# A change to a kernel

A Trainium2 kernel in raw Bass. Each change is traced through the code before it is run; then its result is given, and at the end why.

## The inputs

From the reference program:

~~~python
D_MODEL = 1024
BATCH = 1
SEQ = 512
DEPTH = 2
A_HEADS = 8
A_HEAD_DIM = 64
A_V_DIM = 2 * A_HEAD_DIM
A_WIDTH = A_HEADS * A_V_DIM
B_HEADS = 8
B_QK_DIM = 64
B_V_DIM = 128
B_WIDTH = B_HEADS * B_V_DIM
CONV_WIDTH = 4
CHUNK = 64
Q_BLOCK = 128
ROPE_THETA = 10000.0
EPS = 1e-6
NEG_INIT = -1e30
SPLITS = (
    A_HEADS * 2 * A_HEAD_DIM,
    A_HEADS * 2 * A_HEAD_DIM,
    A_WIDTH,
    A_WIDTH,
    2 * B_HEADS * B_QK_DIM,
    B_WIDTH,
    B_HEADS,
    B_HEADS,
    B_WIDTH,
    B_WIDTH,
    D_MODEL,
    D_MODEL,
)
D_IN = sum(SPLITS)
RET_HEADS = 4
RET_QK_DIM = 128
RET_V_DIM = 256
RET_CHUNK = 128
SB_HEADS = 8
SB_HEAD_DIM = 128
SB_BLOCK = 128
D_FF = 4 * D_MODEL
ROPE_BASE = 10000.0
NORM_EPS = 1e-6
GN_EPS = 1e-5
RET_QK = RET_HEADS * RET_QK_DIM
RET_V = RET_HEADS * RET_V_DIM
SB_W = SB_HEADS * SB_HEAD_DIM
IN_SIZES = (RET_QK, RET_QK, RET_V, RET_V, SB_W, SB_W, SB_W, D_MODEL, D_MODEL)
D_IN_2 = RET_QK * 2 + RET_V * 2 + SB_W * 3 + D_MODEL * 2
def setup_inputs(seed=0):
    out = dict(first_inputs(seed))
    for name, value in second_inputs(seed + 1).items():
        if name != "x":
            out[name + "_2"] = value
    return out
def setup_inputs(seed=0):
    import zlib
    import numpy as np
    out = dict(_drawn_inputs(seed))
    spreads = {}
    factors = {'q_norm_g': 6.205,
     'k_norm_g': 5.398,
     'attn_norm_g': 3.233,
     'conv_b': 5.672,
     'igate_b': 64.0,
     'mlstm_norm_g': 7.953,
     'g_mix_2': 2.984,
     'g_final_2': 7.397,
     'g_mlp_2': 3.921}
    for name, (base, spread) in spreads.items():
        noise = np.random.default_rng([zlib.crc32(name.encode()), seed]).standard_normal(out[name].shape)
        drawn = base * np.exp(spread * noise) if base else spread * noise
        out[name] = __import__('jax').numpy.asarray(drawn.astype(out[name].dtype))
    for name, factor in factors.items():
        out[name] = (out[name] * factor).astype(out[name].dtype)
    return out
~~~

## The kernel

This version passes the check below. Parts that the changes do not touch are left out, as marked.

~~~python
import math
from contextlib import ExitStack, contextmanager
import numpy as np
import concourse.bass as bass
from concourse import mybir
F32 = mybir.dt.float32
F32R = mybir.dt.float32r
BF16 = mybir.dt.bfloat16
I32 = mybir.dt.int32
ACT = mybir.ActivationFunctionType
ALU = mybir.AluOpType
AX_X = mybir.AxisListType.X
P = 128
# ... lines 14 to 17 left out
TB = S // P
# ... lines 19 to 34 left out
RING = 4
# ... lines 36 to 41 left out
C_IDENT = 0
C_MQ = 128
C_MS = 256
C_MX = 768
C_GRP = 896
# ... lines 47 to 54 left out
def constant_arrays():
    c = np.zeros((P, CST), np.float32)
    i = np.arange(P)
    c[:, C_IDENT:C_IDENT + P] = np.eye(P)
    c[:, C_MQ:C_MQ + P] = np.where(i[None, :] <= i[:, None], 0.0, BIG_NEG)
    key_major = np.where(i[:, None] <= i[None, :], 0.0, BIG_NEG)
    c[:, C_MS:C_MS + TB * P] = np.tile(key_major, (1, TB))
    c[:, C_MX:C_MX + P] = np.where(i[None, :] < i[:, None], 0.0, 1.0)
    c[:, C_GRP:C_GRP + P] = (i[:, None] // 64 == i[None, :] // 64)
# ... lines 64 to 78 left out
    return {
        "cst": c,
# ... lines 81 to 136 left out
    def put(self, name, shape, dt=F32):
        size = int(np.prod(shape[1:])) * (2 if dt == BF16 else 4)
        buf = self.nc.alloc_sbuf_tensor_at(name, shape, dt, offset=self.cursor)
        self.cursor += (size + 31) // 32 * 32
        assert self.cursor <= self.end, (name, self.cursor - self.end)
        return buf
class Memory:
    def __init__(self, nc, ctx):
# ... lines 145 to 149 left out
        o_b = o_a + 2 * tile
        o_w = o_b + 2 * tile
        o_u = o_w + 2 * RING * KT * P * 4
        o_rest = o_u + 3 * tile
        kts, kw = [P, KT, S], [P, RING, KT * P]
        place = Region(nc, o_x, o_h)
        self.x = place.put("x", kts)
        place = Region(nc, o_h, o_a)
        self.h_hi = place.put("h_hi", kts, F32R)
        self.h_lo = place.put("h_lo", kts, F32R)
        place = Region(nc, o_a, o_b)
        self.a_hi = place.put("a_hi", kts, F32R)
        self.a_lo = place.put("a_lo", kts, F32R)
        place = Region(nc, o_b, o_w)
        self.b_hi = place.put("b_hi", kts, F32R)
        self.b_lo = place.put("b_lo", kts, F32R)
        place = Region(nc, o_w, o_u)
        self.raw = place.put("raw", kw)
        self.w_hi = place.put("w_hi", kw, F32R)
        place = Region(nc, o_w, o_u)
        self.w_lo = place.put("w_lo", kw, F32R)
        place = Region(nc, o_u, o_rest)
        self.u_hi = place.put("u_hi", kts, F32R)
        self.u_lo = place.put("u_lo", kts, F32R)
        place = Region(nc, o_rest, nc.sbuf_top)
        self.ident = place.put("ident", [P, P])
        self.ones = place.put("ones", [P, P])
# ... lines 177 to 183 stand in the diff
        place.cursor -= TB * P * 2
        self.kept_row = place.put("kept_row", [P, TB * P], BF16)
        self.prm = place.put("prm", [P, 48])
        self.sm = place.put("sm", [P, 96])
        self.gcol = place.put("gcol", [P, B_HEADS, TB])
        self.ecol = place.put("ecol", [P, B_HEADS, TB])
        self.pcol = place.put("pcol", [P, 2, TB])
        end = place.cursor
        place = Region(nc, end, nc.sbuf_top)
        self.cos = place.put("cos", [P, S])
        self.sin = place.put("sin", [P, S])
        at_cos = place.cursor
        place = Region(nc, at_cos, nc.sbuf_top)
        self.negg = place.put("negg", [8, S])
        self.sqk_hi = place.put("sqk_hi", [P, S], F32R)
        place = Region(nc, at_cos, nc.sbuf_top)
        self.sig_a = place.put("sig_a", [P, S])
        self.sig_b = place.put("sig_b", [P, S])
        place = Region(nc, at_cos, nc.sbuf_top)
        self.om = place.put("om", [P, TRI])
        place = Region(nc, at_cos + TRI * 4, nc.sbuf_top)
        self.r_b = place.put("r_b", [P, S])
        place = Region(nc, o_w - S * 4, o_w)
        self.stk_lo = place.put("stk_lo", [P, S], F32R)
        place = Region(nc, o_u + 2 * tile + S * 4, o_rest)
        self.sqk_lo = place.put("sqk_lo", [P, S], F32R)
        self.ssq = place.put("ssq", [P, S])
        self.sq = place.put("sq", [P, S])
        place = Region(nc, o_u + tile, o_rest)
        self.sq_in = place.put("sq_in", kts)
        place = Region(nc, o_h, o_a)
        self.y = place.put("y", kts)
        place = Region(nc, o_a, o_b)
        self.cst = place.put("cst", [P, CST])
# ... lines 218 to 224 left out
        place = Region(nc, o_b, o_w)
        self.wif = place.put("wif", [P, KT, 40])
        self.wif_hi = place.put("wif_hi", [P, KT, 40], F32R)
        self.wif_lo = place.put("wif_lo", [P, KT, 40], F32R)
# ... lines 229 to 240 left out
        place = Region(nc, o_u, o_rest)
# ... lines 242 to 258 left out
        place = Region(nc, o_rest - 2 * S * 4, o_rest)
        self.sz = place.put("sz", [P, S])
        self.o_sb = place.put("o_sb", [P, TB, A_DV])
        place = Region(nc, o_u, o_rest)
# ... lines 263 to 279 left out
        place = Region(nc, o_u, o_rest)
# ... lines 281 to 300 left out
        place = Region(nc, low, o_rest)
        self.rq_cos = place.put("rq_cos", [P, S])
        self.rk_cos = place.put("rk_cos", [P, S])
        place = Region(nc, o_u + 4 * S * 4, o_rest)
        self.ro = place.put("ro", [P, TB, R_DV])
        place = Region(nc, o_u + 8 * S * 4, o_rest)
        self.left = place.put("left", [P, TRI])
        place = Region(nc, o_a, o_w)
        self.up_hi = place.put("up_hi", [P, 16, S], F32R)
        self.up_lo = place.put("up_lo", [P, 16, S], F32R)
        place = Region(nc, o_u, o_rest)
# ... lines 312 to 315 left out
        place = Region(nc, o_u, o_rest)
# ... lines 317 to 320 left out
        place = Region(nc, o_u + 4 * S * 4, o_rest)
# ... lines 322 to 330 left out
raw_in0 raw_in1 raw_in2 raw_in3 acc_free0 acc_free1 split out_ready out_done used w_step pv_done h_ready
misc_free sq_ready ss_done vT_ready vT_done qk_ready scores_done rows_begun score1_done a_ready p_ready turned
v_ready aT_ready on_ready oT_done wif_ready gates_done rows_ready erow_ready pe_step rowsT_done row_in
den_ready row_out bqk_ready bs_done bvT_ready bvT_done bw_ready bv_ready bpv_done bon_ready boT_done sk_ready
z_done svT_ready svT_done om_ready w_ready wT_done sw_hi_ready sw_ready sv_ready so_free so_done rvT_ready rvT_done rqk_ready
rs_done rw_ready rv_ready rpv_done ro_ready roT_done branch_a branch_b u_ready col_in ident_in masks_ready up_ready
act_step x_done gain_in h_hi_ready xsq_ready ssq_added ssq_ready ms_done r_ready scaled gates_scaled tables_scaled sums_read m_ready
up_squared up_hi_ready y_ready prm_in rstd_ready max_ready o_rstd_ready row_ln_ready
rows_m_ready bsig_ready pcol_ready e_ready b_rstd_ready gate_ready og_ready sA_ready sB_ready mask_in
# ... lines 340 to 345 left out
def program(nc, t, out):
    ctx = ExitStack()
    with ctx:
# ... lines 349 to 352 left out
        raw_in = [s[f"raw_in{i}"] for i in range(RING)]
# ... lines 354 to 374 left out
        def _(sp):
            at = Place(sp)
            def panel(w, l, n):
                slot = at.slot(RING)
                sp.wait_ge(s["used"], at.at("panel", 1))
# ... lines 380 to 441 left out
            for i in range(RING):
                sp.wait_ge(raw_in[i], at.at("panel", div=RING, times=16))
        @block.gpsimd
        def _(pool):
            at = Place(pool)
            def split_panel():
                slot = at.slot(RING)
                pool.wait_ge(raw_in[slot], at.at("panel", RING, div=RING, times=16))
                pool.sem_inc(s["w_step"], 1)
                for half in range(2):
# ... lines 452 to 455 left out
                    nc.gpsimd.tensor_tensor(m.w_lo[:, slot, w], m.raw[:, slot, w], m.w_hi[:, slot, w].bitcast(F32),
                                            ALU.subtract).then_inc(s["split"], 1)
                at.add("panel")
            with at.loop((DEPTH * (PANELS_L1 + PANELS_L2)) // RING, panel=RING):
                for _ in range(RING):
                    split_panel()
        @block.tensor
        def _(pe):
            at = Place(pe)
            pe.sem_inc(s["used"], 2)
            pe.sem_inc(s["pv_done"], 1)
            def product(dst, hi, lo, rhs_hi, rhs_lo, first, last, **more):
                nc.tensor.matmul(dst, hi, rhs_lo, start=first, stop=False, **more)
                nc.tensor.matmul(dst, lo, rhs_hi, start=False, stop=False, **more)
                return nc.tensor.matmul(dst, hi, rhs_hi, start=False, stop=last, **more)
            def gemm(x_hi, x_lo, ready=None, before=0, first=0, last=True):
                slot = at.slot(RING)
# ... lines 473 to 484 left out
                mm.then_inc(s["used"], 1)
# ... lines 486 to 498 left out
            def turn4(dst, src):
                for b in range(TB):
                    mm = nc.tensor.transpose(dst[:, b * P:b * P + P], src(b), m.ident[:])
                return mm
            def group_sum(which, ahead):
# ... lines 504 to 506 left out
                if which == 1:
                    nc.tensor.matmul(misc[:], m.grp_r[:], m.sqk_lo[:], start=True, stop=False)
                    mm = nc.tensor.matmul(misc[:], m.grp_r[:], m.sqk_hi[:], start=False, stop=True)
                else:
                    for b in range(TB):
                        mm = nc.tensor.matmul((misc if ahead else first_sums)[:, 2 * b:2 * b + 2],
                                              m.sq_q[:, b * P:b * P + P], m.grp_r[:, 0:P:64].bitcast(F32),
# ... lines 514 to 539 left out
            def weight_turns(g):
                pe.wait_ge(s["a_ready"], at.at("a", times=TB) + (1, 2, 4)[g])
                start = QOFF[groups[g][0]]
                for qb in groups[g]:
                    for sb in range(qb + 1):
                        o = QOFF[qb] + sb * P
                        mm = nc.tensor.transpose(turn[g][:, o - start:o - start + P], m.p0[:, o:o + P], m.ident[:])
# ... lines 547 to 565 left out
            def gate_rows(tiles):
                if tiles[0] == 0:
                    pe.wait_ge(s["wif_ready"], at.at("layer", 1))
                    misc_bank()
                for k in tiles:
                    mm = product(misc[0:40, :], m.wif_hi[:, k], m.wif_lo[:, k], m.h_hi[:, k], m.h_lo[:, k],
                                 k == 0, k == KT - 1)
                if tiles[-1] == KT - 1:
                    mm.then_inc(s["gates_done"], 1)
            def row_turns():
# ... lines 576 to 578 left out
                for i, row in enumerate((m.grow, m.floor)):
                    for b in range(TB):
                        mm = nc.tensor.transpose(rows_turned[:, (i * TB + b) * 8:(i * TB + b) * 8 + 8],
                                                 row[:, b * P:b * P + P], m.ident[0:8, 0:8])
# ... lines 583 to 635 left out
            def stick_turns(a):
                pe.wait_ge(s["w_ready"], at.at("r", times=2) + (a + 1))
                for sb in (0, 1, 3, 2):
                    for qb in range(sb, TB):
                        o = ZOFF[qb] + sb * P
                        mm = nc.tensor.transpose(st[sb][:, (qb - sb) * P:(qb - sb) * P + P], m.om[:, o:o + P],
                                                 m.ident[:])
# ... lines 643 to 678 left out
                if half == 0:
                    pe.wait_ge(s["ro_ready"], at.at("r", 1))
                    misc_bank()
                turn4((misc, m.bank[2])[half], lambda b: m.ro[:, b, half * P:half * P + P]).then_inc(s["roT_done"], 1)
            def merge():
                with at.loop(KT, panel=4, acc=4):
                    h_gemm()
                    h_gemm()
                    pe.wait_ge(s["branch_a"], at.at("merge", 1, times=KT))
                    gemm(m.a_hi, m.a_lo)
                    pe.wait_ge(s["branch_b"], at.at("merge", 1, times=KT))
                    gemm(m.b_hi, m.b_lo)
                at.add("merge")
            def project_merged():
                for n in range(KT):
                    if n == 0:
                        gemm(m.u_hi, m.u_lo, "u_ready", at.at("merge", -1, times=KT) + 1)
                    else:
                        gemm(m.u_hi, m.u_lo)
            def project_up():
                for n in range(KT):
                    for j in range(2):
                        if n == 0:
                            gemm(m.up_hi, m.up_lo, "up_ready", at.at("half", times=16) + 2, first=KT * j, last=j == 1)
                        else:
                            gemm(m.up_hi, m.up_lo, first=KT * j, last=j == 1)
                at.add("half")
# ... lines 706 to 718 stand in the diff
                gate_rows(range(0, 6))
                value_turns(0)
                gate_rows(range(6, KT))
                with at.loop(A_HEADS - 1, panel=4, acc=4, a=1, misc=4):
                    scores()
                    h_gemm()
                    h_gemm()
                    group_sum(0, 1)
                    for g in range(len(groups)):
                        weight_turns(g)
                    h_gemm()
                    group_sum(1, 1)
                    for g in range(len(groups)):
                        values(g)
                    value_turns(1)
                    h_gemm()
                    output_turns()
                    at.add("a")
                scores()
                h_gemm()
                h_gemm()
                h_gemm()
                for g in range(len(groups)):
                    weight_turns(g)
                h_gemm()
                for g in range(len(groups)):
                    values(g)
# ... lines 746 to 822 left out
        def _(act):
            at = Place(act)
            activation = nc.scalar.activation
            def own(ins):
                ins.then_inc(s["act_step"], at.add("own"))
                act.wait_ge(s["act_step"], at.at("own"))
# ... lines 829 to 832 left out
            def panel_done(scaled=True):
# ... lines 834 to 836 left out
                else:
                    act.wait_ge(s["used"], at.at("panel", RING + 1))
# ... lines 839 to 846 left out
            def high_part(hi, ready, scale):
                c = panel_done()
                activation(hi[:], acc[c][:], ACT.Copy, scale=scale).then_inc(ready, 1)
            def copy_out(dst, ready):
                c = panel_done()
                own(activation(dst[:], acc[c][:], ACT.Copy))
                act.sem_inc(acc_free[c], 1)
                act.sem_inc(ready, 1)
            def inv_sqrt(dst, src, scale, eps, ready):
                own(activation(dst, src, ACT.Ln, bias=eps, scale=scale))
                activation(dst, dst, ACT.Exp, scale=-0.5).then_inc(ready, 1)
            def norm():
                for n in range(KT):
                    act.wait_ge(s["x_done"], at.at("norm", times=KT) + (n + 1))
                    if n == 0:
                        act.wait_ge(s["gain_in"], at.at("norm", 1, times=16))
                    activation(m.h_hi[:, n], m.x[:, n], ACT.Copy, scale=m.g_col[:, n:n + 1]).then_inc(s["h_hi_ready"], 1)
                    if n > 1:
                        act.wait_ge(s["ssq_added"], at.at("norm", times=KT) + n)
                    activation((m.sq if n else m.ssq)[:], m.x[:, n], ACT.Square).then_inc(s["xsq_ready"], 1)
                at.add("norm")
            def root_row():
                act.wait_ge(s["ms_done"], at.at("norm"))
                own(activation(m.r_b[:], misc[:], ACT.Ln, bias=m.col[:, 2:3], scale=1.0 / D))
                act.sem_inc(s["misc_free"], 1)
                activation(m.r_b[:], m.r_b[:], ACT.Exp, scale=-0.5).then_inc(s["r_ready"], 1)
            def gain_load(gain):
                act.dma_start(m.g_col[:], gain).then_inc(s["gain_in"], 16)
            def sine_tables():
                act.wait_ge(s["angT_done"], 1)
                activation(m.sin[:], angles_turned[:], ACT.Sin, scale=m.col[:, 1:2])
                own(activation(m.cos[:], angles_turned[:], ACT.Abs))
                activation(m.cos[:], m.cos[:], ACT.Sin, bias=m.col[:, 5:6], scale=-1.0).then_inc(s["sin_ready"], 1)
            def norm_of_input():
                act.wait_ge(s["gain_in"], 16)
                for n in range(KT):
                    act.wait_ge(x_in[n], 16)
                    activation(m.h_hi[:, n], m.x[:, n], ACT.Copy, scale=m.g_col[:, n:n + 1]).then_inc(s["h_hi_ready"], 1)
                for n in range(KT):
                    activation(m.sq_in[:, n], m.x[:, n], ACT.Square).then_inc(s["xsq_ready"], 1)
# ... lines 887 to 892 stand in the diff
            def layer_parameters(l):
                for dst, src in ((m.prm[:, 0:PRM_IN], of_layer("prm", l)),
                                 (m.prm[:, LAM_INIT:LAM_INIT + 1], t["lam_init"][bass.ds(l, 1)].to_broadcast([P, 1])),
                                 (m.lqk[:].rearrange("p a b -> p (a b)"),
                                  t["lambda_qk"][bass.ds(l, 1)].to_broadcast([P, 4 * A_DH])),
                                 (m.wif[:], of_layer("w_gates", l))):
                    act.dma_start(dst, src).then_inc(s["prm_in"], 16)
            def lambda_exponents():
                act.wait_ge(s["lam_sum"], at.at("layer", 1))
                activation(m.sm[:, 10:12], m.sm[:, 8:10], ACT.Exp).then_inc(s["lam_exp"], 1)
            def rotate_halves(dst, src, ready, half):
                for g in range(P // half):
                    act.dma_start(dst[half * g:half * g + half],
                                  src[half * (g ^ 1):half * (g ^ 1) + half]).then_inc(ready, 16)
            def qk_out(which, dst, sq_buf):
                c = panel_done()
                if which == 1:
                    activation(m.sqk_hi[:], acc[c][:], ACT.Square)
                    activation(sq_buf[:], acc[c][:], ACT.Square).then_inc(s["sqk_squared"], 1)
                else:
                    activation(sq_buf[:], acc[c][:], ACT.Square).then_inc(s["sq_ready"], 1)
                own(activation(dst[:], acc[c][:], ACT.Copy, scale=m.prm[:, G_QK + which:G_QK + which + 1]))
                act.sem_inc(s["qk_copied"], 1)
            def group_rstd(which, sq_buf, ahead, turn):
                act.wait_ge(s["ss_done"], at.at("a", ahead, times=2) + turn)
                if which == 1:
                    own(activation(sq_buf[:], misc[:], ACT.Ln, bias=m.col[:, 2:3], scale=1.0 / A_DH))
                    act.sem_inc(s["misc_free"], 1)
                    activation(sq_buf[:], sq_buf[:], ACT.Exp, scale=-0.5).then_inc(s["rstd_ready"], 1)
                else:
# ... lines 923 to 927 left out
                    activation(rows, rows, ACT.Copy, scale=-(A_DH ** -0.5)).then_inc(s["rstd_ready"], 1)
            def values_out(ahead):
                act.wait_ge(s["vT_done"], at.at("a", ahead + 1))
                own(activation(m.v[:].rearrange("p b e -> p (b e)"), (misc if ahead else pv)[:], ACT.Copy))
# ... lines 932 to 943 left out
            def turned_out(g):
                act.wait_ge(s["turned"], at.at("a", times=len(groups)) + (g + 1))
                o = QOFF[groups[g][0]]
                activation(m.p1[:, o:o + turn[g].shape[-1]], turn[g], ACT.Copy).then_inc(s["aT_ready"], 1)
# ... lines 948 to 954 left out
            def sigmoid_out(dst, ready, free):
                c = panel_done()
                ins = activation(dst[:], acc[c][:], ACT.Sigmoid)
# ... lines 958 to 963 left out
            def gate_rows():
                act.wait_ge(s["gates_scaled"], at.at("layer", 1))
                own(activation(m.irow[:], misc[0:8, :], ACT.Identity, bias=m.prm[0:8, BIASES:BIASES + 1]))
                own(activation(m.frow[:], misc[32:40, :], ACT.Identity, bias=m.prm[32:40, BIASES:BIASES + 1]))
                act.sem_inc(s["misc_free"], 1)
# ... lines 969 to 978 left out
            def m_sigmoid(src, dst, ready_src):
                act.wait_ge(ready_src, at.at("pair", 1))
                activation(dst[:], src[:], ACT.Sigmoid).then_inc(s["bsig_ready"], 1)
# ... lines 982 to 991 left out
            def m_values_out(a):
                act.wait_ge(s["bvT_done"], at.at("pair", times=2) + (a + 1))
                own(activation(m.va[a][:, :, 0:B_DV], misc[:].rearrange("p (b e) -> p b e", e=P), ACT.Copy))
# ... lines 995 to 1011 left out
            def stick_weights_high(a):
                for i, (o, n) in enumerate(ST_BANKS):
                    act.wait_ge(s["wT_done"], at.at("r", times=6) + (3 * a + i + 1))
                    activation(m.sw_hi[:, o:o + n], m.bank[2 + i][:, 0:n], ACT.Copy).then_inc(s["sw_hi_ready"], 1)
            def s_values_out(a):
                act.wait_ge(s["svT_done"], at.at("r", times=2) + (a + 1))
                activation(m.sv_hi[:].rearrange("p b e -> p (b e)"), misc[:], ACT.Copy).then_inc(s["sv_hi_ready"], 1)
            def r_weights_high():
                for i, (o, n) in enumerate(ST_BANKS):
                    act.wait_ge(s["rom_ready"], at.at("r", times=3) + (i + 1))
                    activation(m.sw_hi[:, o:o + n], m.om[:, o:o + n], ACT.Copy).then_inc(s["rw_hi_ready"], 1)
            def r_qk_out(dst):
                c = panel_done(scaled=False)
                own(activation(dst[:], acc[c][:], ACT.Copy))
                act.sem_inc(s["rqk_copied"], 1)
            def r_values_out(half):
                act.wait_ge(s["rvT_done"], at.at("r", times=2) + (half + 1))
                activation(m.rv_hi[:, :, half * P:half * P + P], misc[:].rearrange("p (b e) -> p b e", e=P),
                           ACT.Copy).then_inc(s["rv_hi_ready"], 1)
            def merge():
                with at.loop(KT, panel=4, acc=4, scaled=2, u=1, own=2):
                    act.wait_ge(s["u_ready"], at.at("u", 1))
                    sigmoid_out(m.sig_a, s["sA_ready"], free=True)
                    sigmoid_out(m.sig_b, s["sB_ready"], free=True)
                    skip_panel(0)
                    skip_panel(0)
                    at.add("u")
            def skip_projection():
                at.add("panel", PANELS_D)
                at.add("acc", PANELS_D)
# ... lines 1042 to 1051 stand in the diff
            norm_of_input()
            lambda_exponents()
            with at.loop(DEPTH, panel=PANELS_L1, acc=PANELS_L1, scaled=PANELS_L1 - PANELS_D - 2 * KT, norm=1, layer=1,
                         a=A_HEADS, pair=B_HEADS // 2, u=KT, own=ACT_L1) as l:
                root_row()
                gain_load(t["gain_1"][bass.ds(l, 1)].squeeze(0))
                qk_out(1, m.xk, m.sq_k)
                rotate_halves(m.rot_k, m.xk, s["rot_k_in"], 32)
                qk_out(0, m.xq, m.sq_q)
                rotate_halves(m.rot_q, m.xq, s["rot_q_in"], 32)
                group_rstd(1, m.sq_k, 0, 1)
                copy_out(m.vT, s["vT_ready"])
                group_rstd(0, m.sq_q, 0, 2)
                values_out(0)
                gate_rows()
                with at.loop(A_HEADS - 1, panel=4, acc=4, scaled=4, a=1, own=ACT_A):
                    log_exp_tables()
                    exponentials()
                    qk_out(0, m.xq, m.sq_q)
                    rotate_halves(m.rot_q, m.xq, s["rot_q_in"], 32)
                    qk_out(1, m.xk, m.sq_k)
                    group_rstd(0, m.sq_q, 1, 1)
                    rotate_halves(m.rot_k, m.xk, s["rot_k_in"], 32)
                    for g in range(len(groups)):
                        turned_out(g)
                    copy_out(m.vT, s["vT_ready"])
                    group_rstd(1, m.sq_k, 1, 2)
# ... lines 1079 to 1133 left out
                act.wait_ge(s["used"], at.at("panel", RING))
# ... lines 1135 to 1139 left out
            with at.loop(DEPTH, panel=PANELS_L2, acc=PANELS_L2 - 2 * KT, scaled=R_HEADS * 10 + 2 * KT, norm=2,
# ... lines 1141 to 1184 left out
                with at.loop(2, panel=PANELS_UP + PANELS_DOWN, acc=16 + KT, up=16):
                    for n in range(16):
# ... lines 1187 to 1192 left out
                        activation(m.up_hi[:, n], m.mm[n % 2][:], ACT.Copy).then_inc(s["up_hi_ready"], 1)
# ... lines 1194 to 1199 left out
        def _(dve):
            at = Place(dve)
            tt, ts, stt = nc.vector.tensor_tensor, nc.vector.tensor_scalar, nc.vector.scalar_tensor_tensor
# ... lines 1203 to 1206 left out
            def own(ins):
                ins.then_inc(s["dve_step"], at.add("own"))
                dve.wait_ge(s["dve_step"], at.at("own"))
# ... lines 1210 to 1214 left out
            def panel_done():
                dve.wait_ge(s["used"], at.at("panel", RING + 1))
                return take_panel()
            def scaled(read_here=False):
                c = panel_done()
                tt(acc[c][:], acc[c][:], m.r_b[:], ALU.mult).then_inc(s["scaled"], at.add("scaled"))
                if read_here:
                    dve.wait_ge(s["scaled"], at.at("scaled"))
                return c
            def split(hi, lo, src, ready):
                own(ts(hi, src, 1.0, None, ALU.mult))
                tt(lo, src, hi.bitcast(F32), ALU.subtract).then_inc(ready, 1)
            def tile(buf, k):
                return buf[:, bass.ds(k, 1)].squeeze(1) if not isinstance(k, int) else buf[:, k]
            def residual_add(n, panels):
                at.add("panel", panels - 1)
                c = panel_done()
                own(tt(m.x[:, n], m.x[:, n], acc[c][:], ALU.add))
                dve.sem_inc(acc_free[c], 1)
            def h_low(n):
                dve.wait_ge(s["h_hi_ready"], at.at("norm", times=KT) + (n + 1))
                stt(m.h_lo[:, n], m.x[:, n], m.g_col[:, n:n + 1], m.h_hi[:, n].bitcast(F32), ALU.mult,
                    ALU.subtract).then_inc(s["h_ready"], 1)
            def add_and_norm(panels):
                for n in range(KT):
                    residual_add(n, panels)
                    dve.sem_inc(s["x_done"], 1)
                    h_low(n)
                    dve.wait_ge(s["xsq_ready"], at.at("norm", times=KT) + (n + 1))
                    if n:
                        own(tt(m.ssq[:], m.ssq[:], m.sq[:], ALU.add))
# ... lines 1246 to 1262 stand in the diff
            def mask_row():
# ... lines 1264 to 1273 stand in the diff
                tt(m.floor[:], m.erow[:], m.frow[:], ALU.add).then_inc(s["rows_m_ready"], 1)
            def gates_scaled():
                dve.wait_ge(s["gates_done"], at.at("layer", 1))
                tt(misc[0:40, :], misc[0:40, :], m.r_b[0:40], ALU.mult).then_inc(s["gates_scaled"], 1)
            def gate_rows_out():
                ts(m.negg[:], m.erow[:], -1.0, None, ALU.mult).then_inc(s["rows_ready"], 1)
            def cosines(which, ahead, turn, c):
                dve.wait_ge(s["qk_copied"], at.at("a", ahead, times=2) + turn)
                own(stt((m.xq_cos, m.xk_cos)[which][:], acc[c][:], m.prm[:, G_QK + which:G_QK + which + 1], m.cos[:],
                        ALU.mult, ALU.mult))
                dve.sem_inc(acc_free[c], 1)
            def key_squares_low(ahead):
                dve.wait_ge(s["sqk_squared"], at.at("a", ahead + 1))
                tt(m.sqk_lo[:], m.sq_k[:], m.sqk_hi[:].bitcast(F32), ALU.subtract).then_inc(s["sqk_ready"], 1)
            def rotated(which, ahead):
                x, x_cos, rot = ((m.xq, m.xq_cos, m.rot_q), (m.xk, m.xk_cos, m.rot_k))[which]
                dve.wait_ge(s["rot_k_in" if which else "rot_q_in"], at.at("a", ahead + 1, times=64))
                own(tt(rot[:], rot[:], m.sin[:], ALU.mult))
                own(tt(x[:], x_cos[:], rot[:], ALU.add))
            def queries_split():
                split(m.q_hi[:], m.q_lo[:], m.xq[:], s["qk_ready"])
            def keys_split(ahead, turn):
                dve.wait_ge(s["rstd_ready"], at.at("a", ahead, times=2) + turn)
                own(tt(m.xk[:], m.xk[:], m.sq_k[:], ALU.mult))
                split(m.k_hi[:], m.k_lo[:], m.xk[:], s["qk_ready"])
            def maxima(i, ahead):
# ... lines 1300 to 1348 left out
            def convolve(y, kt, ready):
# ... lines 1350 to 1352 left out
                own(ts(y[:], a[:], w[A_TAPS - 1], m.prm[:, bass.ds(kt + CONV_B, 1)], ALU.mult, ALU.add))
# ... lines 1354 to 1409 left out
            def stick_query_low(a, c):
                dve.wait_ge(s["stq_ready"], at.at("r", times=2) + (a + 1))
                own(stt(m.stq_lo[:], acc[c][:], S_DH ** -0.5, m.stq_hi[:].bitcast(F32), ALU.mult, ALU.subtract))
                dve.sem_inc(acc_free[c], 1)
            def stick_key_low(a, c):
                dve.wait_ge(s["sk_ready"], at.at("r", times=2) + (a + 1))
                own(stt(m.stk_lo[:], acc[c][:], 1.0, m.stk_hi[:].bitcast(F32), ALU.mult, ALU.subtract))
# ... lines 1417 to 1422 left out
            def kept_rows():
                nc.vector.memset(m.kept_row[:, 0:(TB - 1) * P], 0.0)
                own(nc.vector.tensor_copy(m.kept_row[:, (TB - 1) * P:], m.mx_b[:]))
            def stick_broken(qb):
                lo, hi = ZOFF[qb], ZOFF[qb] + (qb + 1) * P - 1
                return tt(m.om[:, lo:hi], m.left[:, lo + 1:hi + 1], m.left[:, lo:hi], ALU.subtract)
# ... lines 1429 to 1443 left out
            def stick_values_low(a):
                dve.wait_ge(s["sv_hi_ready"], at.at("r", times=2) + (a + 1))
                own(tt(m.sv_lo[:].rearrange("p b e -> p (b e)"), misc[:],
                       m.sv_hi[:].rearrange("p b e -> p (b e)").bitcast(F32), ALU.subtract))
                dve.sem_inc(s["misc_free"], 1)
                dve.sem_inc(s["sv_ready"], 1)
            def stick_weights_low(a):
                for i, (o, n) in enumerate(ST_BANKS):
                    dve.wait_ge(s["sw_hi_ready"], at.at("r", times=6) + (3 * a + i + 1))
                    ins = tt(m.sw_lo[:, o:o + n], m.bank[2 + i][:, 0:n], m.sw_hi[:, o:o + n].bitcast(F32),
                             ALU.subtract)
                ins.then_inc(s["sw_ready"], 1)
            def r_values_low(half):
                dve.wait_ge(s["rv_hi_ready"], at.at("r", times=2) + (half + 1))
                w = slice(half * P, half * P + P)
                own(tt(m.rv_lo[:, :, w], misc[:].rearrange("p (b e) -> p b e", e=P),
                       m.rv_hi[:, :, w].bitcast(F32), ALU.subtract))
                dve.sem_inc(s["misc_free"], 1)
                dve.sem_inc(s["rv_ready"], 1)
            def stick_branch(i, a):
                dve.wait_ge(s["so_done"], at.at("r", times=2) + (a + 1))
                hi, lo = tile(m.b_hi, i * 2 + a), tile(m.b_lo, i * 2 + a)
                own(ts(hi, m.bank[5][:], 1.0, None, ALU.mult))
                own(tt(lo, m.bank[5][:], hi.bitcast(F32), ALU.subtract))
                dve.sem_inc(s["so_free"], 1)
                dve.sem_inc(s["branch_b"], 1)
            def r_cosines(which, dst):
                dve.wait_ge(s["rqk_copied"], at.at("r", times=2) + (which + 1))
                c = take_panel()
                own(tt(dst[:], acc[c][:], m.cos[:], ALU.mult))
# ... lines 1474 to 1485 left out
            def r_weights_low():
                for i, (o, n) in enumerate(ST_BANKS):
                    dve.wait_ge(s["rw_hi_ready"], at.at("r", times=3) + (i + 1))
                    tt(m.sw_lo[:, o:o + n], m.om[:, o:o + n], m.sw_hi[:, o:o + n].bitcast(F32),
                       ALU.subtract).then_inc(s["rw_ready"], 1)
# ... lines 1491 to 1500 left out
            def r_normalised():
                dve.wait_ge(s["r_rstd_ready"], at.at("r", 1))
                for b in range(TB):
                    ins = ts(m.ro[:, b], m.bank[5 + b // 2][:, (b % 2) * R_DV:(b % 2) * R_DV + R_DV],
                             m.sm[:, 56 + 2 * b:57 + 2 * b], m.sm[:, 64 + b:65 + b], ALU.subtract, ALU.mult)
# ... lines 1506 to 1515 left out
            nc.vector.memset(m.ones[:], 1.0).then_inc(s["masks_ready"], 1)
            dve.wait_ge(s["col_in"], 16)
            dve.wait_ge(s["pos_in"], 16)
            own(nc.vector.tensor_copy(m.posf[:], m.posi[:]))
            for b in range(TB):
                ins = ts(m.ang[:, b * 32:b * 32 + 32], m.col[:, 8:40], m.posf[:, b:b + 1], None, ALU.mult)
            own(ins)
            own(ts(m.turns[:], m.ang[:], 1.0 / (2 * math.pi), None, ALU.mult))
            own(nc.vector.tensor_copy(m.turni[:], m.turns[:]))
            own(nc.vector.tensor_copy(m.turns[:], m.turni[:]))
            own(stt(m.red[:], m.turns[:], -TWO_PI[0], m.ang[:], ALU.mult, ALU.add))
            own(stt(m.red[:], m.turns[:], -TWO_PI[1], m.red[:], ALU.mult, ALU.add))
            own(stt(m.red[:], m.turns[:], -TWO_PI[2], m.red[:], ALU.mult, ALU.add))
            def wrap(x):
                own(ts(m.turns[:], x[:], math.pi, -2 * math.pi, ALU.is_gt, ALU.mult))
                own(tt(x[:], x[:], m.turns[:], ALU.add))
                own(ts(m.turns[:], x[:], -math.pi, 2 * math.pi, ALU.is_lt, ALU.mult))
                own(tt(x[:], x[:], m.turns[:], ALU.add))
            wrap(m.red)
            ts(m.angles[:], m.red[:].rearrange("p (b f) -> p b f", b=TB).unsqueeze(2).to_broadcast([P, TB, 4, 32]),
               SIN_MAX, -SIN_MAX, ALU.min, ALU.max).then_inc(s["angles_ready"], 1)
            dve.wait_ge(s["gain_in"], 16)
            for n in range(KT):
                dve.wait_ge(x_in[n], 16)
                h_low(n)
            dve.wait_ge(s["xsq_ready"], KT)
            own(tt(m.sq_in[:, 0:4], m.sq_in[:, 0:4], m.sq_in[:, 4:8], ALU.add))
# ... lines 1543 to 1563 stand in the diff
                rotated(0, 0)
                queries_split()
                gates_scaled()
                mask_row()
                masked(0, 2)
                other_maxima(0)
                with at.loop(A_HEADS - 1, panel=4, acc=4, scaled=4, a=1, own=DVE_A) as i:
                    c = scaled()
                    weights()
                    cosines(0, 1, 1, c)
                    c = scaled()
                    rotated(0, 1)
# ... lines 1576 to 1583 stand in the diff
                    masked(1, 1)
                    head_gate(c)
                    other_maxima(1)
                    head_branch(i)
                    at.add("a")
                c = scaled()
                weights()
# ... lines 1591 to 1598 stand in the diff
                    nc.vector.memset(va[:, :, B_DV:B_DV + 1], 1.0)
                def gate_columns():
                    dve.wait_ge(s["rowsT_done"], at.at("layer", 1))
                    columns = rows_turned[:, 0:64].rearrange("p (i b h) -> p i h b", i=2, h=B_HEADS)
                    nc.vector.tensor_copy(m.gcol[:], columns[:, 0])
                    own(nc.vector.tensor_copy(m.ecol[:], columns[:, 1]))
                def columns_of_pair(j):
                    ts(m.pcol[:], m.gcol[:, bass.ds(j * 2, 2)], 1.0, None, ALU.mult).then_inc(s["pcol_ready"], 1)
                def diagonals():
                    dve.wait_ge(s["row_in"], at.at("pair", 1, times=16))
                    for a in range(2):
                        tt(m.row_diag[:, a], m.row[:, a], m.ms_b[:], ALU.add).then_inc(s["diag_ready"], 1)
                def queries_and_keys():
                    dve.wait_ge(s["bsig_ready"], at.at("pair", times=2) + 1)
                    own(stt(m.yq[:], m.yq[:], B_DK ** -0.5, m.sgq[:], ALU.mult, ALU.mult))
                    dve.wait_ge(s["bsig_ready"], at.at("pair", times=2) + 2)
                    own(tt(m.yk[:], m.yk[:], m.sgk[:], ALU.mult))
                    split(m.yq_hi[:], m.yq_lo[:], m.yq[:], s["bqk_ready"])
                    split(m.yk_hi[:], m.yk_lo[:], m.yk[:], s["bqk_ready"])
                def pair_of_heads(j):
                    scaled()
                    m_weights(0)
                    m_weights(1)
                    c = scaled()
                    m_gate(0, c)
                    m_denominators(j, 0)
                    m_normalised(0)
                    scaled()
                    m_branch(j, 0)
                    m_denominators(j, 1)
                    m_normalised(1)
                    c = scaled()
                    m_gate(1, c)
                    m_branch(j, 1)
                    at.add("pair")
                queries_and_keys()
                head_gated()
                gate_columns()
                columns_of_pair(0)
                diagonals()
                scaled()
                split(tile(m.a_hi, A_HEADS - 1), tile(m.a_lo, A_HEADS - 1), m.sz[:], s["branch_a"])
                at.add("a")
                at.add("layer")
                with at.loop(B_HEADS // 2 - 1, panel=8, acc=8, scaled=8, pair=1, own=DVE_B) as j:
                    pair_of_heads(j)
                    columns_of_pair(j + 1)
                    convolve(m.yq, j + 1, s["yq_ready"])
                    convolve(m.yk, j + 5, s["yk_ready"])
                    diagonals()
                    scaled()
                    queries_and_keys()
# ... lines 1651 to 1657 stand in the diff
                         r=R_HEADS, u=KT, up=32, own=DVE_L2):
                dve.wait_ge(s["table_in"], at.at("second", 1, times=32))
                dve.wait_ge(s["r_ready"], at.at("norm"))
                for table in (m.cos, m.sin):
                    tt(table[:], table[:], m.r_b[:], ALU.mult).then_inc(s["tables_scaled"], 1)
                at.add("second")
                with at.loop(R_HEADS, panel=12, acc=12, scaled=10, r=1, own=DVE_R) as i:
                    dve.wait_ge(s["tables_scaled"], at.at("second", times=2))
                    r_cosines(0, m.rq_cos)
                    r_cosines(1, m.rk_cos)
                    dve.wait_ge(s["rotq2_in"], at.at("r", 1, times=32))
                    r_rotated(m.rq, m.rrq, m.rq_cos)
                    split(m.rq_hi[:], m.rq_lo[:], m.rq[:], s["rqk_ready"])
                    scaled()
                    dve.wait_ge(s["rotk2_in"], at.at("r", 1, times=32))
                    r_rotated(m.rk, m.rrk, m.rk_cos)
                    split(m.rk_hi[:], m.rk_lo[:], m.rk[:], s["rqk_ready"])
                    scaled()
                    r_values_low(0)
                    query = scaled()
                    stick_query_low(0, query)
                    r_values_low(1)
                    r_weights()
                    r_weights_low()
                    key = scaled()
                    stick_key_low(0, key)
                    r_statistics()
# ... lines 1685 to 1707 left out
                for f in range(2):
                    for n in range(16):
# ... lines 1710 to 1714 left out
                        tt(m.up_lo[:, n], m.mm[n % 2][:], m.up_hi[:, n].bitcast(F32),
                           ALU.subtract).then_inc(s["up_ready"], 1)
# ... lines 1717 to 1774 left out
~~~

## The check

Each version is built for the chip and then run in the instruction-level simulator with its race detector on. The run must end, and the outputs must be finite and agree with the reference within bounds. A version can fail by a data race, a semaphore race, a deadlock, NaN or inf, wrong values, a read of memory that it has not written, or a refusal by the build. The simulator fills memory that was never written with NaN and refuses most reads of bytes that still belong to an earlier tile.

## Change 1, to the kernel above

~~~diff
--- before.py
+++ after.py
@@ -177,7 +177,6 @@
         self.g_col = place.put("g_col", [P, KT])
         self.grp_r = place.put("grp_r", [P, P], F32R)
         self.col = place.put("col", [P, 40])
-        self.ident_b = place.put("ident_b", [P, P], BF16)
         self.mq_b = place.put("mq_b", [P, P], BF16)
         self.mx_b = place.put("mx_b", [P, P], BF16)
         self.ms_b = place.put("ms_b", [P, TB * P], BF16)
@@ -706,13 +705,12 @@
             pe.wait_ge(s["ident_in"], 16)
             pe.wait_ge(s["angles_ready"], 1)
             turn4(angles_turned, lambda b: m.angles[:, b].rearrange("p r f -> p (r f)")).then_inc(s["angT_done"], 1)
-            pe.sem_inc(s["used"], RING - 2)
             with at.loop(DEPTH, panel=PANELS_L1, acc=PANELS_L1, norm=1, layer=1, merge=1,
                          a=A_HEADS, pair=B_HEADS // 2, misc=PE_MISC_L1):
                 first_panel()
                 mean_square()
                 h_gemm()
-                pe.wait_ge(s["masks_ready"], 6)
+                pe.wait_ge(s["masks_ready"], 5)
                 group_sum(1, 0)
                 h_gemm()
                 group_sum(0, 0)
@@ -887,6 +885,10 @@
                 act.preload_act_table_set("trig_and_small")
                 sine_tables()
                 log_exp_tables()
+                act.wait_ge(s["mask_in"], 16)
+                for dst, src in ((m.grp_r, C_GRP), (m.mq_b, C_MQ), (m.mx_b, C_MX)):
+                    activation(dst[:], m.cst[:, src:src + P], ACT.Copy).then_inc(s["masks_ready"], 1)
+                activation(m.ms_b[:], m.cst[:, C_MS:C_MS + TB * P], ACT.Copy).then_inc(s["masks_ready"], 1)
                 at.add("norm")
             def of_layer(name, l):
                 return t[name][bass.ds(l, 1)].squeeze(0)
@@ -1042,10 +1044,10 @@
             cst = t["cst"]
             act.dma_start(m.posi[:], t["positions"]).then_inc(s["pos_in"], 16)
             act.dma_start(m.col[:], cst[:, C_INVF:C_INVF + 40]).then_inc(s["col_in"], 16)
+            act.dma_start(m.ident[:], cst[:, C_IDENT:C_IDENT + P]).then_inc(s["ident_in"], 16)
             gain_load(t["gain_0"][0])
             for n in range(1, KT, 2):
                 act.dma_start(m.x[:, n], t["x"][n]).then_inc(x_in[n], 16)
-            act.dma_start(m.ident[:], cst[:, C_IDENT:C_IDENT + P]).then_inc(s["ident_in"], 16)
             layer_parameters(0)
             act.dma_start(m.cst[:, C_MQ:C_INVF], cst[:, C_MQ:C_INVF]).then_inc(s["mask_in"], 16)
             act.wait_ge(s["col_in"], 16)
@@ -1246,17 +1248,20 @@
                     dve.sem_inc(s["ssq_added"], 1)
                 dve.sem_inc(s["ssq_ready"], 1)
                 at.add("norm")
-            def lambdas():
+            def lambda_sums():
                 dve.wait_ge(s["prm_in"], at.at("layer", 1, times=PRM_DMAS * 16))
                 own(tt(m.lqp[:], m.lqk[:].rearrange("p (a two) d -> p a two d", two=2)[:, :, 0],
                        m.lqk[:].rearrange("p (a two) d -> p a two d", two=2)[:, :, 1], ALU.mult))
                 nc.vector.tensor_reduce(m.sm[:, 8:10], m.lqp[:], AX_X, ALU.add).then_inc(s["lam_sum"], 1)
+            def gate_weights_high():
+                own(ts(m.wif_hi[:], m.wif[:], 1.0, None, ALU.mult))
+            def gate_weights_low():
+                tt(m.wif_lo[:], m.wif[:], m.wif_hi[:].bitcast(F32), ALU.subtract).then_inc(s["wif_ready"], 1)
+            def lambdas():
                 lam_init, gain = m.prm[:, LAM_INIT:LAM_INIT + 1], m.prm[:, G_A_SCALED:G_A_SCALED + 1]
                 neg_lambda = m.prm[:, NEG_LAMBDA:NEG_LAMBDA + 1]
                 own(ts(gain, lam_init, -1.0, 1.0, ALU.mult, ALU.add))
                 own(tt(gain, gain, m.prm[:, G_A:G_A + 1], ALU.mult))
-                own(ts(m.wif_hi[:], m.wif[:], 1.0, None, ALU.mult))
-                tt(m.wif_lo[:], m.wif[:], m.wif_hi[:].bitcast(F32), ALU.subtract).then_inc(s["wif_ready"], 1)
                 dve.wait_ge(s["lam_exp"], at.at("layer", 1))
                 own(tt(neg_lambda, m.sm[:, 11:12], m.sm[:, 10:11], ALU.subtract))
                 own(tt(neg_lambda, neg_lambda, lam_init, ALU.subtract))
@@ -1264,10 +1269,11 @@
                 nc.vector.memset(m.mq_row[:, 0:(TB - 1) * P], 0.0)
                 nc.vector.tensor_copy(m.mq_row[:, (TB - 1) * P:], m.mq_b[:])
                 own(nc.vector.memset(m.zrow[:], 0.0))
-            def gate_rows():
+            def forget_logarithms():
                 dve.wait_ge(s["row_ln_ready"], at.at("layer", 1))
                 own(ts(m.fcum[:], m.frow[:], 0.0, None, ALU.min))
                 own(tt(m.fcum[:], m.fcum[:], m.lrow[:], ALU.subtract))
+            def gate_rows():
                 own(nc.vector.tensor_tensor_scan(m.frow[:], m.fcum[:], m.zrow[:], 0.0, ALU.add, ALU.add))
                 own(tt(m.grow[:], m.irow[:], m.frow[:], ALU.subtract))
                 own(nc.vector.tensor_tensor_scan(m.erow[:], m.grow[:], m.grow[:], BIG_NEG, ALU.max, ALU.max))
@@ -1543,21 +1549,21 @@
             own(tt(m.sq_in[:, 0:2], m.sq_in[:, 0:2], m.sq_in[:, 2:4], ALU.add))
             tt(m.ssq[:], m.sq_in[:, 0], m.sq_in[:, 1], ALU.add).then_inc(s["ssq_ready"], 1)
             at.add("norm")
-            lambdas()
-            dve.wait_ge(s["mask_in"], 16)
-            dve.wait_ge(s["ident_in"], 16)
-            for dst, src in ((m.ident_b, m.ident[:]), (m.mq_b, m.cst[:, C_MQ:C_MQ + P]),
-                             (m.ms_b, m.cst[:, C_MS:C_MS + TB * P]), (m.mx_b, m.cst[:, C_MX:C_MX + P])):
-                nc.vector.tensor_copy(dst[:], src).then_inc(s["masks_ready"], 1)
-            ts(m.grp_r[:], m.cst[:, C_GRP:C_GRP + P], 1.0, None, ALU.mult).then_inc(s["masks_ready"], 1)
-            dve.wait_ge(s["masks_ready"], 6)
+            dve.sem_inc(s["used"], RING - 2)
+            lambda_sums()
+            dve.wait_ge(s["masks_ready"], 5)
             dve.wait_ge(s["sin_ready"], 1)
             with at.loop(DEPTH, panel=PANELS_L1, acc=PANELS_L1, scaled=PANELS_L1 - PANELS_D - 2 * KT, norm=1, layer=1,
                          a=A_HEADS, pair=B_HEADS // 2, u=KT, own=DVE_L1):
                 dve.wait_ge(s["r_ready"], at.at("norm"))
-                cosines(1, 0, 1, scaled())
+                c = scaled()
+                gate_weights_high()
+                cosines(1, 0, 1, c)
                 key_squares_low(0)
-                cosines(0, 0, 2, scaled())
+                c = scaled()
+                gate_weights_low()
+                cosines(0, 0, 2, c)
+                lambdas()
                 rotated(1, 0)
                 keys_split(0, 1)
                 scaled()
@@ -1576,8 +1582,8 @@
                     queries_split()
                     cosines(1, 1, 2, c)
                     key_squares_low(1)
+                    scaled()
                     rotated(1, 1)
-                    scaled()
                     keys_split(1, 2)
                     head_normalised()
                     c = scaled()
@@ -1591,8 +1597,9 @@
                 head_gate(c)
                 convolve(m.yq, 0, s["yq_ready"])
                 convolve(m.yk, 4, s["yk_ready"])
+                forget_logarithms()
+                scaled()
                 gate_rows()
-                scaled()
                 head_normalised()
                 gate_rows_out()
                 for va in m.va:
@@ -1651,7 +1658,7 @@
                     scaled()
                 pair_of_heads(B_HEADS // 2 - 1)
                 merge()
-                lambdas()
+                lambda_sums()
                 add_and_norm(1)
             kept_rows()
             with at.loop(DEPTH, panel=PANELS_L2, acc=PANELS_L2 - 2 * KT, scaled=R_HEADS * 10 + 2 * KT, norm=2, second=1,
~~~

### Trace

1. The hunks, in diff order:
- Memory: `ident_b` is dropped, so every buffer after `col` moves down 256 bytes.
- PE: `pe.sem_inc(s["used"], RING - 2)` goes; the `masks_ready` wait falls from 6 to 5.
- ACT `norm_of_input`: waits `mask_in` and copies four masks out of `cst`, each raising `masks_ready`.
- ACT prologue: the `ident` DMA is issued earlier.
- DVE: `lambdas` splits into `lambda_sums`, `gate_weights_high`, `gate_weights_low` and `lambdas`.
- DVE `gate_rows` splits off `forget_logarithms`.
- DVE prologue: the mask copies and the waits on `mask_in` and `ident_in` go; `dve.sem_inc(s["used"], RING - 2)` is added.
- DVE loops: `scaled()` moves before `rotated(1, 1)` and before `gate_rows()`; the loop end calls `lambda_sums()`.

2. Memory. `ident_b` was [128, 128] BF16, 256 bytes per partition. The cursor moves down by a multiple of 32, so alignment holds. `kept_row` still steps back by `TB * P * 2` onto `ms_b`, which is still put last. The printed transposes use `m.ident`, and no printed line reads `ident_b`. The layout shrinks.

3. Masks. Are there five increments? The `ones` memset gives 1, the ACT loop over `grp_r`, `mq_b` and `mx_b` gives 3, and `ms_b` gives 1, total 5. A wait for 5 needs all of them, whichever engine comes last. The source `m.cst[:, C_MQ:C_INVF]` covers columns 128 onward up to `C_INVF`, so all four sources are inside it. Its DMA is issued in the ACT prologue before `norm_of_input()`, and ACT waits `mask_in` 16 before reading. ACT may write SBUF in F32R, as it does for `h_hi` and others, and in BF16. `cst` lies over `a_hi`; DVE writes `a_hi` only after its own wait for 5, which the reads precede. This place closes.

4. Waits removed from DVE. The `ident_in` wait served only the read into `ident_b`; PE keeps `pe.wait_ge(s["ident_in"], 16)` before its transposes. The `mask_in` wait served reads that now sit on ACT behind the same wait. Nothing else printed on DVE leans on either.

5. Lambdas. Is the order kept? Prologue `lambda_sums()` waits for layer 1's parameters and raises `lam_sum`; ACT's `lambda_exponents()` answers with `lam_exp`; the loop's `lambdas()` waits `lam_exp` at `at("layer", 1)`, which is 1 on the first trip and 2 on the second, since `at.add("layer")` comes later. The loop-end `lambda_sums()` waits the next layer's parameters, as the old call there did. Own increments per trip were 1 + 1 + 4 and remain 1 (sums) + 1 (high) + 4 (the rest), so `DVE_L1` need not move.

6. Gate weights. `wif_hi` is written after the first `scaled()`, and `wif_lo` with `wif_ready` after the second. PE waits `wif_ready` in `gate_rows(range(0, 6))`, after its panels for keys and queries. DVE's two `scaled()` calls need only those panels and `r_ready`, so no cycle arises. The `own` between high and low orders the read of `wif_hi`.

7. Moved `scaled()`. In the head loop it needs PE's third `h_gemm`, which follows `weight_turns`; those need `weights()`, earlier on DVE, and ACT's earlier work. The accumulator was freed by `cosines(0, 1, 1, c)`. ACT issues the `rot_k` DMAs before that panel's `copy_out`. Before `gate_rows()`, the fourth `h_gemm` comes after `weight_turns` and ahead of `values`, needing no gate rows in printed lines. `forget_logarithms` still precedes the scan, each step behind `own`. No deadlock appears.

8. The `used` semaphore. PE opens with `pe.sem_inc(s["used"], 2)`. SP's `panel` waits `s["used"], at.at("panel", 1)`: panel 0 needs 1, panel 1 needs 2, panel 2 needs 3, panel 3 needs 4, panel 4 needs 5. PE's gemm adds one per panel through `mm.then_inc(s["used"], 1)`. Before the change the extra 2 came from PE, ahead of the first gemm in program order, so value 3 or 4 always meant that grant. Now the extra 2 comes from DVE.

9. Does anything order PE's first gemm after the DVE increment? Panel 0 multiplies `h_hi` and `h_lo`. In program order the last `h_low(n)` raises `h_ready` before DVE waits `s["xsq_ready"], KT`, adds the squares in three steps, raises `ssq_ready` and only then reaches `dve.sem_inc(s["used"], RING - 2)`. The wait for the sum belongs to `mean_square()`, after `first_panel()`. The body of `first_panel` is left out, but its operands need nothing from the sum. So two orders are open: DVE first gives 2, 4, 5; PE first gives 2, 3, 5 (or 2, 3, 4, 6 if a second gemm could also get ahead).

10. Which waits see the difference? SP for panel 2 waits for 3. With DVE first it is met by the DVE grant; with PE first it is met by panel 0's gemm while the DVE grant is still pending. Two unordered increments on different engines can meet one wait. Timing makes the PE-first order plausible: after the last `h_low` PE has little left of panel 0, while DVE has adds of 4, 2 and 1 tiles.

11. Do the later waits suffer too? A value of 5 implies at least one gemm, since 2 + 2 is 4, so slot 0 is not reused early. The fault is in the grant for slots 2 and 3.

12. The old increment also stood behind the transpose of `m.angles`. The DVE increment waits on `x_in`, `gain_in` and ACT's squares, none of which follow `angT_done`, so it says nothing about that PE read. Where `m.angles` lies is in lines left out; if it lies in slots 2 or 3, the DMA of panel 2 or 3 could also overwrite it during the read. The verdict does not need this.

13. Weighing. Masks, lambdas, gate weights and the moved `scaled()` calls close. What remains is `used`, raised by both PE and DVE with no order between them, and SP's wait for 3 that either can meet. That is a semaphore race on the printed lines; a data race in slots 2 and 3 is a possible companion. The forecast is that the race detector objects to `used`.

Verdict before the run: it fails with a semaphore race (chance of passing: 24 in 100).

### Result

The version failed with a semaphore race.

~~~text
SemaphoreRace: DVE (I-7738) increments semaphore 109:used from 3 to 5 and is not ordered after SP (I-10416)'s wait for it >= 1, which can be met by PE (I-1177) (incremented it to 2) and also by this update: on hardware the wait may pass after either.
~~~

## Trying a fix

Step 9 found the unordered DVE grant. The message adds SP's wait for 1 to step 10's wait for 3: PE's opening grant (to 2) meets it, yet DVE's 3-to-5 update is ordered after neither. The moved `RING - 2` grant returns to PE, before every gemm.

~~~diff
--- before.py
+++ after.py
@@ -706,4 +706,5 @@
             pe.wait_ge(s["angles_ready"], 1)
             turn4(angles_turned, lambda b: m.angles[:, b].rearrange("p r f -> p (r f)")).then_inc(s["angT_done"], 1)
+            pe.sem_inc(s["used"], RING - 2)
             with at.loop(DEPTH, panel=PANELS_L1, acc=PANELS_L1, norm=1, layer=1, merge=1,
                          a=A_HEADS, pair=B_HEADS // 2, misc=PE_MISC_L1):
@@ -1550,5 +1551,4 @@
             tt(m.ssq[:], m.sq_in[:, 0], m.sq_in[:, 1], ALU.add).then_inc(s["ssq_ready"], 1)
             at.add("norm")
-            dve.sem_inc(s["used"], RING - 2)
             lambda_sums()
             dve.wait_ge(s["masks_ready"], 5)
~~~

PE alone raises `used` on the printed lines, to 2, to 4 and then once per panel, so program order fixes what meets each wait and the totals stay the same. The grant stands where the passing version had it. The main risk is a fault hidden so far: `lambda_sums()` at the loop end no longer waits for `lam_exp`, and left-out users of `sm` or left-out waits on `masks_ready` may depend on the old order. Chance of passing: 71 in 100.

The patched version passed the check.

The run confirms that with the second grant back on PE the check finds no race in `used`, and that no other fault in the kept hunks hid behind it; no hunk was tested alone, and the patched version was not run on a chip. The patch cures the fault and gives up one part of the change, the grant from DVE. The forecast's fears about `lam_exp` and `masks_ready` were guesses at left-out lines.

## Why change 1 failed

An increment that a wait for at least a count did not count is safe when it is ordered after the wait or after the increments that it counted. The message reports that the first order is missing; on the printed lines no DVE wait ahead of its grant follows PE's opening increment, so the second is missing too. Before the change, PE's program order kept both grants and every gemm increment in one sequence.

On a chip, wait 1 alone is harmless, because slots 0 and 1 are granted unconditionally. Wait 3 could be met by a gemm before DVE's grant; whether slots 2 and 3 then hold live data depends on left-out layout lines. Not run.

The trace in hindsight. The forecast was right. Steps 8 and 9 decided it: the second grant moved to DVE, with nothing ordering it against PE. Step 9's order 2, 3, 5 fits the message. Its "So two orders are open" misses a third: DVE's grant may also come before PE's opening one, and that is the order in which DVE's grant alone meets the wait for 1.

Step 11 is too narrow in "The fault is in the grant for slots 2 and 3": the race reported is at the wait for 1, which guards slot 0, and DVE's 2 from 0 meets it. Its arithmetic that 5 implies a gemm holds. Step 10 tested only the wait for 3; that exposure is real by the code but was not reported.

Step 9 leaned on the left-out body of `first_panel`. The doubt of step 12, a data race in slots 2 and 3, is not settled by the result; the patched version has PE's grant after the transposes in program order, as before the change.

To carry over. When an increment of a counted semaphore moves to another engine, test every wait from the lowest value up, asking whether the moved increment, alone or with others in any open order, could help to meet it and what orders it after that wait or after the increments that the wait counted.
